# A change to a kernel

A Trainium2 kernel in Tile for eight cores. Each change is traced through the code before it is run; then its result is given, and at the end why.

## The inputs

From the reference program:

~~~python
D_MODEL = 1024
BATCH = 1
SEQ = 256
DEPTH = 2
GRID_W = 64
CTX_LEN = 256
HEAD_DIM = D_MODEL // 16
FNET_GROUPS = 4
FNET_GROUP_DIM = D_MODEL // 8
FNET_WIDTH = FNET_GROUPS * FNET_GROUP_DIM
RET_HEADS = 4
RET_QK_DIM = HEAD_DIM
RET_V_DIM = 2 * HEAD_DIM
RET_CHUNK = 128
EVEN_SPLITS = (FNET_WIDTH,
               FNET_WIDTH + RET_HEADS * RET_QK_DIM,
               FNET_WIDTH + 2 * RET_HEADS * RET_QK_DIM,
               FNET_WIDTH + 2 * RET_HEADS * RET_QK_DIM + RET_HEADS * RET_V_DIM)
EVEN_IN_WIDTH = FNET_WIDTH + 2 * RET_HEADS * RET_QK_DIM + 2 * RET_HEADS * RET_V_DIM
EVEN_OUT_WIDTH = FNET_WIDTH + RET_HEADS * RET_V_DIM
DIFF_HEADS = 8
DIFF_V_DIM = 2 * HEAD_DIM
ODD_IN_WIDTH = 3 * DIFF_HEADS * 2 * HEAD_DIM
ODD_OUT_WIDTH = DIFF_HEADS * DIFF_V_DIM
Q_BLOCK = 128
ROPE_BASE = 10000.0
FFN_DIM = 256 * ((8 * D_MODEL // 3 + 255) // 256)
N_EXPERTS = 8
TOP_K = 2
EXPERT_DIM = 7 * D_MODEL // 2
N_MOD = 6
EPS = 1e-6
~~~

The reference program's inputs, by name, type and shape, before any split over the cores:

~~~text
x: bfloat16 [1, 256, 1024]
c: bfloat16 [1, 1024]
ctx: bfloat16 [1, 256, 1024]
c_ctx: bfloat16 [1024]
w_mod: bfloat16 [2, 1024, 6144]
b_mod: bfloat16 [2, 6144]
w_in_even: bfloat16 [1, 1024, 2048]
w_out_even: bfloat16 [1, 1024, 1024]
ret_decay_fwd: bfloat16 [1, 4]
ret_decay_bwd: bfloat16 [1, 4]
ffn_w1: bfloat16 [1, 1024, 2816]
ffn_w3: bfloat16 [1, 1024, 2816]
ffn_w2: bfloat16 [1, 2816, 1024]
w_in_odd: bfloat16 [1, 1024, 3072]
w_out_odd: bfloat16 [1, 1024, 1024]
q_norm_gain: bfloat16 [1, 64]
k_norm_gain: bfloat16 [1, 64]
lambda_q1: bfloat16 [1, 64]
lambda_k1: bfloat16 [1, 64]
lambda_q2: bfloat16 [1, 64]
lambda_k2: bfloat16 [1, 64]
subln_gain: bfloat16 [1, 128]
w_router: bfloat16 [1, 1024, 8]
moe_w1: bfloat16 [1, 8, 1024, 3584]
moe_w3: bfloat16 [1, 8, 1024, 3584]
moe_w2: bfloat16 [1, 8, 3584, 1024]
~~~

## The kernel

This version passes the check below. Parts that the changes do not touch are left out, as marked.

~~~python
import numpy as np
import ml_dtypes
import concourse.bass as bass
from concourse import mybir
BF = mybir.dt.bfloat16
F32 = mybir.dt.float32
HF = mybir.dt.float16
I32 = mybir.dt.int32
ACT = mybir.ActivationFunctionType
OP = mybir.AluOpType
AX = mybir.AxisListType
G8 = [list(range(8))]
ALL = ("core_a", "core_b", "hbm")
EPS = 1e-6
LAM_INIT = 0.8 - 0.6 * float(np.exp(-0.3 * 1))
def input_shard_spec():
    return {
        "w_mod": (None, None, ALL),
# ... lines 19 to 21 left out
        "ffn_w3": (None, None, ALL),
# ... lines 23 to 60 left out
def kernel(tc, ins, outs):
    nc = tc.nc
    pid = nc.partition_id()
    head = pid // 2
    role = pid % 2
# ... lines 66 to 73 left out
    class Block:
        def __init__(self, outs_, n):
            self.cm = tc.collective(replica_groups=G8, shared_outs=outs_, sems=n)
            self.cc = self.cm.__enter__()
            self.left = list(self.cc.sems)
        def send(self, out, in_, **pat):
            r_ = self.left.pop(0)
            inc = self.cc.remote_dma_broadcast_einops(out, in_, remote_sem=r_, **pat)
            self.cc.wait_inc(r_, inc, acquire=[out])
        def gather(self, out, in_):
            self.send(out, in_, repeat="R p f -> S p R f")
        def shuffle(self, out, in_):
            self.send(out, in_, rearrange="R p S f -> S p R f")
        def end(self):
            self.cm.__exit__(None, None, None)
    def allgather(out, in_):
# ... lines 90 to 92 left out
    V, P = nc.vector, nc.gpsimd
# ... lines 94 to 101 left out
    S, T = InOrder(nc.scalar), InOrder(nc.tensor)
    SILU, LNEXP = "silu_and_others", "natural_log_exp_and_others"
    D_ = nc.sync.dma_start
    def gate(after, loads):
        for out, in_ in loads:
            i = D_(out=out, in_=in_)
            tc.add_manual_dep(i.ins, after.ins.name, mybir.DependencyInfo(mybir.DependencyClass.Sync, mybir.DependencyReason.DATA), reason="load window")
    with tc.sbuf_pool(name="keep", bufs=1) as keep, tc.sbuf_pool(name="moe13", bufs=1) as m13:
        kt = lambda ap: ap.rearrange("(kt p) n -> p kt n", p=128)
# ... lines 111 to 113 left out
        identb = bft[:, 0:128]
        upper = bft[:, 128:256]
        identf = fpt[:]
        rel = bft[:, 1536:2048]
        iota = bft[:, 2048:2304]
        onesb = keep.tile([128, 128], BF, name="onesb")
        V.memset(onesb[:], 1.0)
        identh = keep.tile([128, 128], HF, name="identh")
        epsb = keep.tile([128, 1], F32, name="epsb")
        V.memset(epsb[:], EPS)
        mods = keep.tile([128, 2, 8, 12], F32, name="mods")
        own = keep.tile([128, 2, 6, 2], F32, name="own")
        xT = keep.tile([128, 512], F32, name="xT")
# ... lines 127 to 138 left out
        for e, w, nme in ((0, mw1, "moe_w1"), (0, mw3, "moe_w3"), (1, mw1, "moe_w1")):
            src = kt(ins[nme][0, e])
            for k in range(8):
                resident.append((w[e][:, k:k + 1, :], src[:, k:k + 1, :]))
        def take(n):
            return [resident.pop(0) for _ in range(min(n, len(resident)))]
        def modview(l):
            return mods[:, l].rearrange("p r (t s) -> p (r t) s", s=2).rearrange("p (j d) s -> p j d s", j=6)
# ... lines 147 to 149 left out
        with tc.sbuf_pool(name="early", bufs=1) as E, tc.psum_pool(name="pse", bufs=1) as PS:
            NB = {"tr": 2, "mm": 4, "st": 1}
            def ps(tag, shape=[128, 512], dt=F32):
                return PS.tile(shape, dt, tag=tag, bufs=NB[tag], name=tag)
            we = kt(ins["w_in_even"][0])
            cc16 = E.tile([16, 128], BF, name="cc16")
            bm = E.tile([1, 2, 768], BF, name="bm", tag="bq")
            xn = E.tile([128, 4, 1024], BF, name="xn", tag="A")
            wm0 = E.tile([128, 8, 768], BF, name="wm0", tag="wm")
            wi = E.tile([128, 8, 512], BF, name="wi", tag="wi")
            dec = E.tile([128, 2], BF, name="dec")
            D_(out=xn[:, 0:2, :], in_=ins["ctx"][0].rearrange("(t p) d -> p t d", p=128))
            D_(out=bft[:, 0:128], in_=bft_d[:, 0:128])
            D_(out=xn[:, 2:4, :], in_=ins["x"][0].rearrange("(t p) d -> p t d", p=128))
            D_(out=cc16[0:8, :], in_=ins["c_ctx"].rearrange("(k p) -> k p", p=128))
            D_(out=cc16[8:16, :], in_=ins["c"].rearrange("o (k p) -> (o k) p", p=128))
            wmd = kt(ins["w_mod"][0])
            for i, nme in enumerate(("ret_decay_fwd", "ret_decay_bwd")):
                D_(out=dec[:, i:i + 1], in_=ins[nme][0:1, bass.ds(head, 1)].partition_broadcast(128))
            D_(out=wm0[:, :, 0:384], in_=wmd[:, :, 0:384])
            D_(out=bft[:, 1536:2048], in_=bft_d[:, 1536:2048])
            D_(out=wm0[:, :, 384:768], in_=wmd[:, :, 384:768])
            D_(out=bm[:], in_=ins["b_mod"].rearrange("(o l) n -> o l n", o=1))
            D_(out=ropet[:], in_=role_d[bass.ds(role, 1)].rearrange("o p f -> p (o f)"))
            D_(out=wi[:, :, 192:256], in_=we[:, :, bass.ds(head * 64 + 768, 64)])
            D_(out=wi[:, :, 256:384], in_=we[:, :, bass.ds(head * 128 + 1024, 128)])
            lamv = E.tile([128, 4, 64], BF, name="lamv")
            gains = E.tile([128, 2, 64], BF, name="gains")
            subg = E.tile([128, 1], BF, name="subg")
            rope1 = E.tile([128, 256], F32, name="rope1")
            wo = E.tile([128, 8, 128], BF, name="wo", tag="wo")
            fw1 = E.tile([128, 8, 352], BF, name="fw1", tag="fw1")
            fw3 = E.tile([128, 8, 352], BF, name="fw3", tag="fw3")
            fw2 = E.tile([128, 3, 1024], BF, name="fw2", tag="fw2")
# ... lines 184 to 189 stand in the diff
                        (wi[:, :, 384:512], we[:, :, bass.ds(head * 128 + 1536, 128)]),
                        (bft[:, 128:1536], bft_d[:, 128:1536])] + loads_1()
# ... lines 192 to 198 stand in the diff
            def loads_4():
                r = []
                wod = kt(ins["w_in_odd"][0])
                for q in (1, 2, 0):
                    r.append((wi1[:, :, q * 128:(q + 1) * 128], wod[:, :, bass.ds(pid * 128 + q * 1024, 128)]))
                r.append((wo1[:], kt(ins["w_out_odd"][0])))
                return r
            def loads_5():
                r = [(wr[:], kt(ins["w_router"][0])), (rope1[:], role_d[1, :, 0:256]),
                     (gains[:, 0, :], ins["q_norm_gain"][0:1, :].partition_broadcast(128)),
                     (gains[:, 1, :], ins["k_norm_gain"][0:1, :].partition_broadcast(128)),
                     (subg[:], ins["subln_gain"].rearrange("o d -> d o"))]
                for q, nme in enumerate(("lambda_q1", "lambda_k1", "lambda_q2", "lambda_k2")):
                    r.append((lamv[:, q, :], ins[nme][0:1, :].partition_broadcast(128)))
# ... lines 213 to 216 left out
            def warm(n, then=None):
                for j in range(n):
                    m = T.matmul(scr[:], lhsT=zer[:, 0:128], rhs=zer[:], start=True, stop=True)
                    if j == 1 and then:
                        then(m)
            S.preload_act_table_set(LNEXP)
            O_ = InOrder(V)
            warm(13)
            mhalf = E.tile([128, 2], F32, name="mhalf")
            V.memset(mhalf[:], -0.5)
            csl = E.tile([128, 2, 8], HF, name="csl")
            cf = E.tile([128, 3, 16], F32, name="cf")
            def silu_c():
                cps = ps("tr", [128, 16], BF)
                T.transpose(cps[:], cc16[:], identb[0:16, 0:16])
                O_.tensor_copy(cf[:, 0], cps[:])
                O_.tensor_scalar(out=cf[:, 1], in0=cps[:], scalar1=-1.0, scalar2=80.0, op0=OP.mult, op1=OP.min)
                S.activation(out=cf[:, 1], in_=cf[:, 1], func=ACT.Exp)
                yield
# ... lines 236 to 244 stand in the diff
                    T.matmul(mp[:, 2 * t:2 * t + 2], lhsT=bm[0:1, l, t * 128:(t + 1) * 128], rhs=onesb[0:1, 0:2],
# ... lines 246 to 259 stand in the diff
            junk = E.tile([128, 1024], BF, name="junk", tag="junk")
            junkv = E.tile([128, 1024], BF, name="junkv", tag="u", bufs=2)
            xc = E.tile([128, 4, 128], BF, name="xc")
            hT = E.tile([128, 8, 512], HF, name="hT", tag="C")
            def square(t):
                if t % 2 == 0:
                    S.activation(out=junk[:], in_=xn[:, t, :], func=ACT.Square, accum_out=ss0[:, t:t + 1])
                else:
                    O_.scalar_tensor_tensor(out=junkv[:], in0=xn[:, t, :], scalar=1.0, in1=xn[:, t, :], op0=OP.mult, op1=OP.mult, accum_out=ss0[:, t:t + 1])
            def scale(t):
                O_.tensor_scalar(out=xs[:, t, :], in0=xn[:, t, :], scalar1=r0[:, t:t + 1], scalar2=None, op0=OP.mult)
            tps = {}
            def turn(h):
                for b in range(2):
                    tp = ps("mm")[:].bitcast(HF).rearrange("p (d i) -> p d i", d=4)
                    for dd in range(4):
                        for t in range(2):
                            T.transpose(tp[:, dd, t * 128:(t + 1) * 128], xs[:, 2 * h + t, (b * 4 + dd) * 128:(b * 4 + dd + 1) * 128], identh[:])
                    tps[h, b] = tp
# ... lines 279 to 281 left out
            O_.tensor_copy(identh[:], identb)
# ... lines 283 to 299 left out
            DR = E.tile([128, 2112], F32, name="DR", tag="DR")
            D = DR[:, 0:1024].rearrange("p (t i) -> p t i", t=4)
            relq = DR[:, 1024:2048].rearrange("p (t i) -> p t i", t=2)
            O_.tensor_copy(decf[:], dec[:])
            O_.tensor_scalar(out=nab[:], in0=decf[:], scalar1=-1.0, scalar2=None, op0=OP.mult)
            O_.tensor_tensor(out=nab[:], in0=nab[:], in1=decf[:], op=OP.min)
            S.activation(out=nab[:], in_=nab[:], func=ACT.Exp)
            S.activation(out=nab[:], in_=nab[:], func=ACT.Ln, bias=1.0)
            O_.tensor_copy(xc[:], xn[:, :, bass.ds(pid * 128, 128)])
            O_.scalar_tensor_tensor(out=lg[:], in0=decf[:], scalar=0.0, in1=nab[:], op0=OP.min, op1=OP.subtract)
            O_.tensor_scalar(out=relp[:], in0=rel, scalar1=0.0, scalar2=lg[:, 0:1], op0=OP.max, op1=OP.mult)
            O_.tensor_scalar(out=reln[:], in0=rel, scalar1=0.0, scalar2=lg[:, 1:2], op0=OP.min, op1=OP.mult)
            O_.tensor_scalar(out=relq[:, 0], in0=rel, scalar1=256.0, scalar2=lg[:, 0:1], op0=OP.add, op1=OP.mult)
            O_.tensor_tensor(out=relp[:], in0=relp[:], in1=reln[:], op=OP.subtract)
# ... lines 314 to 330 stand in the diff
                        d = b * 4 + dd
                        sl, src = hT[:, d, s * 256:(s + 1) * 256], tps[s, b][:, dd, :]
                        if b == 0:
                            O_.tensor_scalar(out=sl, in0=src, scalar1=mv0[:, 1, d, s:s + 1], scalar2=mv0[:, 0, d, s:s + 1],
                                             op0=OP.mult, op1=OP.add)
# ... lines 336 to 344 stand in the diff
            v_sb = E.tile([128, 4, 128], BF, name="v_sb", tag="v1")
            for t in range(2):
                pp = ps("mm")
                for k in range(8):
                    T.matmul(pp[:, 0:192], lhsT=hT[:, k, t * 128:(t + 1) * 128], rhs=wi[:, k, 192:384], start=(k == 0), stop=(k == 7))
                S.copy(kc[:, t, :], pp[:, 0:64])
                S.copy(v_sb[:, t, :], pp[:, 64:192])
            for t in range(2):
                pp = ps("mm")
# ... lines 354 to 376 stand in the diff
                    T.matmul(up[:, q * 256:(q + 1) * 256], lhsT=f_sb[:, k, :], rhs=bft[:, 256 + k * 512 + q * 256:256 + k * 512 + (q + 1) * 256],
                             start=(k == 0), stop=(k == 1))
            qkp = ps("tr", [64, 6, 128], BF)
            qkT = E.tile([64, 768], BF, name="qkT", tag="qkT")
            for t in range(2):
# ... lines 382 to 406 stand in the diff
            op_ = ps("mm")
            for a in range(4):
                T.matmul(op_[:, 0:256], lhsT=v_sb[:, a, :], rhs=SD[:, a, :], start=(a == 0), stop=(a == 3))
# ... lines 410 to 468 stand in the diff
            hid = E.tile([128, 2, 3, 256], BF, name="hid")
            rbs, zs = {}, {}
            def ffn_r(s, loads):
                sm, i = sums_of(s, evYf[:, s], f"sm{s}")
# ... lines 473 to 483 stand in the diff
                S.copy(rb[:], rbp[:])
                rbs[s] = rb
            def ffn13(s, a, loads=None):
                o, n = HT[a]
                z = ps("mm")
                for i, w in enumerate((fw1, fw3)):
                    for k in range(8):
                        m = T.matmul(z[0:n, i * 256:(i + 1) * 256], lhsT=w[:, k, o:o + n], rhs=evY[:, s, k, 0:256], start=(k == 0), stop=(k == 7))
                        if loads and i == 0 and k == 0:
                            gate(m, loads)
                zs[s, a] = z
            def ffn_act(s, a):
                o, n = HT[a]
# ... lines 497 to 506 stand in the diff
                    z = ps("mm")
                    for dd in range(2):
                        for a, (o, n) in enumerate(HT):
                            T.matmul(z[:, dd * 256:(dd + 1) * 256], lhsT=fw2[0:n, a, (d + dd) * 128:(d + dd + 1) * 128], rhs=hid[0:n, s, a, :],
# ... lines 511 to 517 stand in the diff
            payZf = E.tile([128, 2, 132], F32, name="payZ", tag="payY")
            payZ = payZf[:].bitcast(HF)
            evZf = E.tile([128, 2, 8, 132], F32, name="evZ", tag="DR")
            evZ = evZf[:].bitcast(HF)
            def x2(s):
                xp = ps("mm")
                for rr in range(8):
# ... lines 525 to 537 stand in the diff
            ffn_act(0, 0)
            ffn_act(0, 1)
            ffn13(0, 2)
            ffn_act(0, 2)
            ffn13(1, 0)
            ffn_r(1, None)
# ... lines 544 to 554 stand in the diff
            O_.tensor_copy(shr[:], mv1[:, 0])
            bq = E.tile([128, 2, 384], F32, name="bq", tag="bq")
            for s in range(2):
                c0 = 128 if s == 0 else 0
                b2 = ps("mm")
                for k in range(8):
                    T.matmul(b2[:, c0:384], lhsT=shr[:, k, s:s + 1].to_broadcast([128, 128]), rhs=wi1[:, k, c0:384], start=(k == 0), stop=(k == 7))
# ... lines 562 to 568 stand in the diff
            cc4 = rope1[:, 0:128].rearrange("p (t c) -> p t c", t=2).unsqueeze(2).to_broadcast([128, 2, 2, 64])
            ss4 = rope1[:, 128:256].rearrange("p (t c) -> p t c", t=2).unsqueeze(2).to_broadcast([128, 2, 2, 64])
            O_.tensor_tensor(out=ccg[:], in0=cc4, in1=gain4, op=OP.mult)
            for h in range(2):
                O_.tensor_tensor(out=ssg[:, :, :, h * 32:(h + 1) * 32], in0=ss4[:, :, :, h * 32:(h + 1) * 32],
                                in1=gain4[:, :, :, (1 - h) * 32:(2 - h) * 32], op=OP.mult)
            x2(1)
            blk.end()
            warm(3)
            v1 = E.tile([128, 4, 128], BF, name="v1", tag="v1")
            qkT1 = E.tile([128, 1024], HF, name="qkT1", tag="qkT")
            def rnat(s):
                sm, _ = sums_of(s, evZf[:, s], f"sm{s}")
                r = E.tile([128, 2], F32, tag=f"rn{s}", name="rn")
                rsq(r[:], sm[:], 1024)
                return r
            fa = E.tile([128, 5, 256], F32, name="fa", tag="fw1")
            fbb = E.tile([128, 5, 256], F32, name="fbb", tag="fw3")
# ... lines 587 to 589 left out
            for t in range(2):
                z = ps("mm")
                for k in range(8):
                    T.matmul(z[:, 0:256], lhsT=evZ[:, 0, k, t * 128:(t + 1) * 128], rhs=wi1[:, k, 128:384], start=(k == 0), stop=(k == 7))
                V.scalar_tensor_tensor(out=uc[:, t].rearrange("p m d -> p (m d)"), in0=z[:, 0:128], scalar=rc[:, t:t + 1], in1=bq[:, 0, 128:256], op0=OP.mult, op1=OP.add)
                V.scalar_tensor_tensor(out=v1[:, t, :], in0=z[:, 128:256], scalar=rc[:, t:t + 1], in1=bq[:, 0, 256:384], op0=OP.mult, op1=OP.add)
            warm(3)
            def norm_a(u, usq, uss):
                S.activation(out=usq, in_=u.rearrange("p a m d -> p (a m d)"), func=ACT.Square)
                V.tensor_reduce(out=uss, in_=usq.rearrange("p (a d) -> p a d", a=4), axis=AX.X, op=OP.add)
                rsq(uss, uss, 64)
            def norm_b(u, uss):
                uf = u.rearrange("p a m d -> p (a m) d")
                V.tensor_tensor(out=uf, in0=uf, in1=uss.unsqueeze(2).to_broadcast([128, 4, 64]), op=OP.mult)
            uss = E.tile([128, 3, 4], F32, name="uss")
            unc = E.tile([128, 2, 2, 64], HF, name="unc")
            norm_a(uc, fa[:, 1], uss[:, 2])
            norm_b(uc, uss[:, 2])
            V.tensor_tensor(out=unc[:], in0=uc, in1=gains[:, 1, :].unsqueeze(1).unsqueeze(1).to_broadcast([128, 2, 2, 64]), op=OP.mult)
            rl_ = rnat(1)
            ul, zl = [r4(fa[:, 2 + t]) for t in range(2)], []
            for t in range(2):
                z = ps("mm")
                zl.append(z)
                for k in range(8):
                    m = T.matmul(z[:, 0:384], lhsT=evZ[:, 1, k, t * 128:(t + 1) * 128], rhs=wi1[:, k, :], start=(k == 0), stop=(k == 7))
                    if t == 0 and k == 0:
                        gate(m, take(13))
                V.scalar_tensor_tensor(out=fa[:, 2 + t], in0=z[:, 0:256], scalar=rl_[:, t:t + 1], in1=bq[:, 1, 0:256], op0=OP.mult, op1=OP.add)
                norm_a(ul[t], (fa[:, 4], fbb[:, 4])[t], uss[:, t])
            tq = ps("tr", [128, 2, 128], HF)
            for t in range(2):
                T.transpose(tq[:, t, :], unc[:, t].rearrange("p m d -> p (m d)"), identh[:])
            S.copy(qkT1[:, 256:512], tq[:].rearrange("p a b -> p (a b)"))
            warm(4)
            qkv_ = qkT1[:].rearrange("p (b c) -> p b c", c=512)
            for t in range(2):
                norm_b(ul[t], uss[:, t])
                w1_, w2_ = r4(fbb[:, 2 * t]), r4(fbb[:, 2 * t + 1])
                V.tensor_tensor(out=w1_, in0=ul[t], in1=ccg[:, t].unsqueeze(2).to_broadcast([128, 2, 2, 64]), op=OP.mult)
                for h in range(2):
                    V.tensor_tensor(out=w2_[:, :, :, h * 32:(h + 1) * 32], in0=ul[t][:, :, :, (1 - h) * 32:(2 - h) * 32],
                                    in1=ssg[:, t, :, h * 32:(h + 1) * 32].unsqueeze(2).to_broadcast([128, 2, 2, 32]), op=OP.mult)
                un = E.tile([128, 2, 2, 64], HF, tag="t1", bufs=2, name="un")
                V.tensor_tensor(out=un[:], in0=w1_, in1=w2_, op=OP.add)
                tq = ps("tr", [128, 2, 128], HF)
                for a in range(2):
                    T.transpose(tq[:, a, :], un[:, a].rearrange("p m d -> p (m d)"), identh[:])
                S.copy(qkv_[:, :, t * 128:(t + 1) * 128], tq[:])
                if t == 0:
                    warm(3)
            for t in range(2):
                V.scalar_tensor_tensor(out=v1[:, 2 + t, :], in0=zl[t][:, 256:384], scalar=rl_[:, t:t + 1], in1=bq[:, 1, 256:384], op0=OP.mult, op1=OP.add)
            lp = E.tile([128, 2, 64], F32, name="lp", tag="qk")
            O_.tensor_tensor(out=lp[:], in0=lamv[:, 0:4:2, :], in1=lamv[:, 1:4:2, :], op=OP.mult)
            lsum = E.tile([128, 2], F32, name="lsum")
            O_.tensor_reduce(out=lsum[:], in_=lp[:], axis=AX.X, op=OP.add)
            S.activation(out=lsum[:], in_=lsum[:], func=ACT.Exp)
            O_.scalar_tensor_tensor(out=nlam[:], in0=lsum[:, 1:2], scalar=-LAM_INIT, in1=lsum[:, 0:1], op0=OP.add, op1=OP.subtract)
# ... lines 649 to 654 left out
            for t in range(2):
                for m in range(2):
                    z = ps("mm")
                    T.matmul(z[:], lhsT=qkT1[m * 64:(m + 1) * 64, t * 128:(t + 1) * 128], rhs=qkT1[m * 64:(m + 1) * 64, 256:768], start=True, stop=True)
                    O_.tensor_reduce(out=stt[:, t, m:m + 1], in_=z[:], axis=AX.X, op=OP.max)
# ... lines 660 to 664 left out
            for t in range(2):
                oo = ps("mm", [128, 2, 128], F32)
                oos.append(oo)
                for m in range(2):
                    tp = ps("tr", [128, 4, 128], BF)
                    for a in range(4):
                        T.transpose(tp[:, a, :], Pe[:, t, m, a * 128:(a + 1) * 128], identb)
                    V.tensor_copy(PT[:, t, m], tp[:])
# ... lines 673 to 677 left out
            for t in range(2):
                oo = oos[t]
                o1 = E.tile([128, 128], F32, tag="t2", bufs=2, name="o1")
                V.tensor_scalar(out=o1[:], in0=oo[:, 0, :], scalar1=stt[:, t, 6:7], scalar2=None, op0=OP.mult)
                V.scalar_tensor_tensor(out=o1[:], in0=oo[:, 1, :], scalar=stt[:, t, 7:8], in1=o1[:], op0=OP.mult, op1=OP.add)
                S.activation(out=sq[:, t, 0:128], in_=o1[:], func=ACT.Square, accum_out=stt[:, t, 8:9])
                rsq(stt[:, t, 9:10], stt[:, t, 8:9], 128)
                on = E.tile([128, 128], BF, tag=f"on{t}", name="on")
                V.tensor_scalar(out=on[:], in0=o1[:], scalar1=stt[:, t, 9:10], scalar2=None, op0=OP.mult)
                to = ps("tr", [128, 128], BF)
                T.transpose(to[:], on[:], identb)
                V.tensor_scalar(out=pay5[:, t * 128:(t + 1) * 128], in0=to[:], scalar1=sgf[:], scalar2=None, op0=OP.mult)
            ev5 = E.tile([128, 8, 256], BF, name="ev5", tag="C")
            V.tensor_copy(shm[:].unsqueeze(2), mv1[:, 3, :, 1:2])
# ... lines 692 to 694 left out
            V.tensor_scalar(out=dg5[:], in0=identb, scalar1=own[:, 1, 5, 1:2], scalar2=None, op0=OP.mult)
            allgather(ev5[:], pay5[:])
            warm(4, lambda m: gate(m, take(3)))
            lbp = ps("st", [128, 16], F32)
# ... lines 699 to 701 left out
            warm(2)
            xp = ps("mm")
            for k in range(8):
                T.matmul(xp[:, 0:256], lhsT=wo1[:, k, :], rhs=ev5[:, k, :], start=(k == 0), stop=(k == 7))
            O_.scalar_tensor_tensor(out=x3T[:], in0=xp[:, 0:256], scalar=own[:, 1, 2, 1:2], in1=xT[:, 256:512], op0=OP.mult, op1=OP.add)
            y3 = E.tile([128, 256], F32, name="y3", tag="sgy")
            y3b = E.tile([128, 256], BF, name="y3b", tag="pay1b")
            V.tensor_scalar(out=y3b[:], in0=x3T[:], scalar1=own[:, 1, 4, 1:2], scalar2=None, op0=OP.mult)
            S.activation(out=y3[:], in_=x3T[:], func=ACT.Copy, scale=own[:, 1, 4, 1:2])
            S.activation(out=sq[:, 0], in_=x3T[:], func=ACT.Square)
            wrf = E.tile([128, 8], F32, name="wrf")
            O_.tensor_copy(wrf[:].unsqueeze(1), wr[:, bass.ds(pid, 1), :])
            ty = ps("tr", [128, 256], BF)
            for t in range(2):
                T.transpose(ty[:, t * 128:(t + 1) * 128], y3b[:, t * 128:(t + 1) * 128], identb)
            V.tensor_copy(payX[:, 0:256], ty[:])
            stp = ps("st", [128, 32], F32)
            for t in range(2):
                T.matmul(stp[:, t * 9:t * 9 + 8], lhsT=y3[:, t * 128:(t + 1) * 128], rhs=wrf[:], start=True, stop=True)
                T.matmul(stp[:, t * 9 + 8:t * 9 + 9], lhsT=sq[:, 0, t * 128:(t + 1) * 128], rhs=onesb[:, 0:1], start=True, stop=True)
            O_.tensor_copy(payXf[:, 128:146], stp[:, 0:18])
        with tc.sbuf_pool(name="late", bufs=1, reuse_waits="tile") as L, tc.psum_pool(name="psl", bufs=1) as PL:
            mw2 = [L.tile([128, 14, 1024], BF, name="mw2_0", tag="mw2_0")]
            mw3.append(L.tile([128, 8, 1792], BF, name="mw3_1", tag="mw3_1"))
            src3 = kt(ins["moe_w3"][0, 1])
            def w2_loads(e):
                src = kt(ins["moe_w2"][0, e])
                return [(mw2[e][:, :, c:c + 256], src[:, :, c:c + 256]) for c in range(0, 1024, 256)]
# ... lines 730 to 737 left out
            def stl(dt=F32, shape=[128, 512]):
                return PL.tile(shape, dt, tag="st", bufs=1, name="st")
            mvl = modview(1)
            evXf = L.tile([128, 8, 146], F32, name="evX", tag="evX")
            evX = evXf[:].bitcast(BF)
            allgather(evXf[:], payXf[:])
            zer = keep_zer
            def warm(n):
                for _ in range(n):
                    T.matmul(yt[0][:], lhsT=zer[:, 0:128], rhs=zer[:], start=True, stop=True)
# ... lines 748 to 752 left out
            i = V.tensor_reduce(out=lg2[:], in_=evXf[:, :, 128:146].rearrange("p r f -> p f r"), axis=AX.X, op=OP.add)
            gate(i, resident + w2_loads(0) + [(mw3[1][:, :, c:c + 256], src3[:, :, c:c + 256]) for c in range(0, 1792, 256)])
            lgv = lg2[:].rearrange("p (t c) -> p t c", t=2)
            r3 = L.tile([128, 2], F32, name="r3")
            S.activation(out=r3[:].unsqueeze(2), in_=lgv[:, :, 8:9], func=ACT.Ln, scale=1.0 / 1024, bias=epsb[:])
# ... lines 758 to 765 left out
            for t in range(2):
                V.scalar_tensor_tensor(out=logit[:, t], in0=lgv[:, t, 0:8], scalar=r3[:, t:t + 1], in1=lb[:], op0=OP.mult, op1=OP.add)
            for t in range(2):
                V.max(out=m8[:, t], in_=logit[:, t])
            for t in range(2):
                V.tensor_scalar(out=selb[:, t], in0=logit[:, t, bass.ds(head * 2, 2)], scalar1=m8[:, t, 1:2], scalar2=None, op0=OP.is_ge)
# ... lines 772 to 782 left out
            T.matmul(posp[:, 2:4], lhsT=onesb[:], rhs=selb[:, 0], start=False, stop=True)
            T.matmul(posp[:, 4:6], lhsT=onesb[:], rhs=selb[:, 0], start=True, stop=False)
            T.matmul(posp[:, 4:6], lhsT=onesb[:], rhs=selb[:, 1], start=False, stop=True)
# ... lines 786 to 790 left out
            O_.scalar_tensor_tensor(out=cnti[:], in0=cntf[:, 1:2], scalar=512.0, in1=cntf[:, 0:1], op0=OP.mult, op1=OP.add)
# ... lines 792 to 804 left out
            warm(4)
# ... lines 806 to 822 left out
            def gather_e(e):
                for d in range(0, 8, 2):
# ... lines 825 to 829 left out
                    for dd in range(2):
                        h_, z_, b_ = he[d // 2 % 2][:, e, d // 4 * 2 + dd, :], z[:, dd * 256:(dd + 1) * 256], shm[:, d + dd:d + dd + 1]
                        if d // 2 % 2 == 0:
                            O_.tensor_scalar(out=h_.shape_from_register(rv_[e]), in0=z_.shape_from_register(rv_[e]), scalar1=b_, scalar2=None, op0=OP.add)
# ... lines 834 to 837 left out
            V.tensor_scalar(out=sm2[:, 4:6], in0=sm2[:, 2:4], scalar1=1.0, scalar2=None, op0=OP.add)
            V.reciprocal(sm2[:, 6:8], sm2[:, 4:6])
            V.tensor_tensor(out=gato[:], in0=gat[:, :, bass.ds(head * 2, 2)], in1=sm2[:, 6:8].unsqueeze(2).to_broadcast([128, 2, 2]), op=OP.mult)
# ... lines 841 to 843 left out
            def gate_t(e):
                gp2 = stl(BF, [128, 2, 256])
                for st in range(2):
                    for t in range(2):
                        T.transpose(gp2[:, st, t * 128:(t + 1) * 128], Pg[:, e, t, st * 128:(st + 1) * 128], identb)
# ... lines 849 to 855 left out
            def move(j, dst, src):
                if j % 2:
                    S.copy(dst, src)
                else:
                    O_.tensor_copy(dst, src)
# ... lines 861 to 869 left out
            def turn_pair(e, j):
                y = yt[2 + j % 2]
                for dd in range(2):
                    for st in range(2):
                        o_, i_ = y[:, st * 256 + dd * 128:st * 256 + (dd + 1) * 128], identb
                        if st:
                            o_, i_ = o_.shape_from_register(rt_[4 + e]), i_.shape_from_register(rt_[4 + e])
                        T.matmul(o_, lhsT=yT[e, j][:, dd * 256 + st * 128:dd * 256 + (st + 1) * 128], rhs=i_, start=True, stop=True)
                move(j + 1, Y[:, e, :, j * 256:(j + 1) * 256], y[:].rearrange("p (s c) -> p s c", s=2))
            def combine_pair(j):
                z = znext()
                for dd in range(2):
                    d = 2 * j + dd
                    for i, (st, e) in enumerate(((0, 0), (1, 0), (1, 1), (0, 1))):
                        zz, gg = z[:, dd * 256:(dd + 1) * 256], G[:, e, st, :]
                        if st:
                            zz, gg = zz.shape_from_register(rt_[2 + e]), gg.shape_from_register(rt_[2 + e])
                        T.matmul(zz, lhsT=Y[:, e, st, d * 128:(d + 1) * 128], rhs=gg, start=(i == 0), stop=(i == 3))
                move(j, mo[:, :, 2 * j:2 * j + 2, :].rearrange("p t a b -> p a t b"), z[:].rearrange("p (a t b) -> p a t b", a=2, t=2))
            for e in range(2):
                for o in range(14):
# ... lines 891 to 895 left out
                    sl = sl2[o % 3]
                    S.activation(out=sl[:].shape_from_register(ra_[e]), in_=z[:, 0:256].shape_from_register(ra_[e]), func=ACT.Silu)
                    O_.tensor_tensor(out=hm[:, e, o, :], in0=z[:, 256:512], in1=sl[:], op=OP.mult)
# ... lines 899 to 902 left out
                if e == 0:
# ... lines 904 to 907 left out
                    for t in range(2):
                        T.transpose(xt_[:, t * 128:(t + 1) * 128], x3T[:, t * 128:(t + 1) * 128], identf)
# ... lines 910 to 926 left out
            blk = Block([mr[:, 0], mr[:, 1], evo[:, 0], evo[:, 1]], 4)
            for t in range(2):
                blk.shuffle(mr[:, t], mo[:, t])
            for t in range(2):
# ... lines 931 to 933 left out
                V.tensor_tensor(out=po[:, t], in0=xo[:, 0:128], in1=x3n[:, t * 128:(t + 1) * 128], op=OP.add)
                blk.gather(evo[:, t], po[:, t])
            blk.end()
            for t in range(2):
                nc.sync.dma_start(out=outs[0][0, t * 128:(t + 1) * 128, :].rearrange("p (r f) -> p r f", r=8), in_=evo[:, t])
~~~

## The check

Each version is built for the chip and then run in the instruction-level simulator with its race detector on. The run must end, and the outputs must be finite and agree with the reference within bounds. A version can fail by a data race, a semaphore race, a deadlock, NaN or inf, wrong values, a read of memory that it has not written, or a refusal by the build. The simulator fills memory that was never written with NaN and refuses most reads of bytes that still belong to an earlier tile. Tile gives a tile its slot at its first write; tiles of one tag take their slots in the order in which the code first writes them, while other ready work may be reordered; a deadlock over slots is found when the kernel is built.

## Change 1, to the kernel above

~~~diff
--- before.py
+++ after.py
@@ -184,6 +184,7 @@
             wm1 = E.tile([128, 8, 768], BF, name="wm1", tag="wm")
             wi1 = E.tile([128, 8, 384], BF, name="wi1", tag="wi")
             wo1 = E.tile([128, 8, 128], BF, name="wo1", tag="wo")
+            wm1d = kt(ins["w_mod"][1])
             def loads_0():
                 return [(wi[:, :, 128:192], we[:, :, bass.ds(head * 64 + 512, 64)]),
                         (wi[:, :, 0:128], we[:, :, bass.ds(head * 128, 128)]),
@@ -192,7 +193,8 @@
             def loads_1():
                 return [(wo[:], kt(ins["w_out_even"][0])),
                         (fw1[:], kt(ins["ffn_w1"][0])),
-                        (fw3[:], kt(ins["ffn_w3"][0]))]
+                        (fw3[:], kt(ins["ffn_w3"][0])),
+                        (wm1[:, :, 0:384], wm1d[:, :, 0:384])]
             def loads_2():
                 return [(fw2[:, 0:2, :], kt(ins["ffn_w2"][0, 0:256])),
                         (fw2[0:96, 2, :], ins["ffn_w2"][0, 256:352]), (bft[:, 2048:2304], bft_d[:, 2048:2304])] + loads_5()
@@ -236,9 +238,11 @@
                 O_.tensor_scalar(out=cf[:, 1], in0=cf[:, 1], scalar1=1.0, scalar2=None, op0=OP.add)
                 O_.reciprocal(cf[:, 2], cf[:, 1])
                 O_.tensor_tensor(out=csl[:].rearrange("p s k -> p (s k)"), in0=cf[:, 0], in1=cf[:, 2], op=OP.mult)
-            def mod_layer(l, wm, loads=None, gather=None):
+            def mod_send(l, wm, gather, between=0):
                 mp = ps("st")
                 for t in range(6):
+                    if t == 3:
+                        warm(between)
                     for k in range(8):
                         T.matmul(mp[:, 2 * t:2 * t + 2], lhsT=wm[:, k, t * 128:(t + 1) * 128], rhs=csl[:, :, k],
                                  start=(k == 0), stop=False)
@@ -246,14 +250,15 @@
                              start=False, stop=True)
                 mine = E.tile([128, 12], F32, name=f"mmine{l}")
                 i = O_.tensor_copy(mine[:], mp[:, 0:12])
-                (gather or allgather)(mods[:, l], mine[:])
-                if loads is not None:
-                    gate(i, loads)
+                gather(mods[:, l], mine[:])
+                return i
+            def mod_done(l):
                 mv = modview(l)
                 for j in (1, 4):
-                    V.tensor_scalar(out=mv[:, j], in0=mv[:, j], scalar1=1.0, scalar2=None, op0=OP.add)
-                V.tensor_copy(own[:, l].unsqueeze(2), mv[:, :, bass.ds(pid, 1), :])
+                    O_.tensor_scalar(out=mv[:, j], in0=mv[:, j], scalar1=1.0, scalar2=None, op0=OP.add)
                 return mv
+            def mod_own(l):
+                O_.tensor_copy(own[:, l].unsqueeze(2), modview(l)[:, :, bass.ds(pid, 1), :])
             ss0 = E.tile([128, 4], F32, name="ss0")
             r0 = E.tile([128, 4], F32, name="r0")
             xs = E.tile([128, 4, 1024], HF, name="xs", tag="B")
@@ -314,17 +319,18 @@
             S.activation(out=relq[:, 0], in_=relq[:, 0], func=ACT.Exp, bias=ropet[:, 257:258])
             O_.tensor_scalar(out=reln[:], in0=rel, scalar1=-256.0, scalar2=lg[:, 1:2], op0=OP.add, op1=OP.mult)
             S.activation(out=D[:, 2:4].rearrange("p t i -> p (t i)"), in_=relp[:], func=ACT.Exp, bias=ropet[:, 256:257])
-            mv0 = mod_layer(0, wm0, loads_0())
+            gate(mod_send(0, wm0, allgather, 2), loads_0())
             S.activation(out=relq[:, 1], in_=reln[:], func=ACT.Exp, scale=-1.0, bias=ropet[:, 257:258])
             ev1 = E.tile([128, 2, 8, 256], BF, name="ev1", tag="A")
             ev1a, ev1b = ev1[:, 0], ev1[:, 1]
             evYf = E.tile([128, 2, 8, 132], F32, name="evY", tag="B")
             evY = evYf[:].bitcast(HF)
-            blk = Block([ev1a, ev1b, evYf[:, 0], evYf[:, 1]], 4)
+            blk = Block([ev1a, ev1b, evYf[:, 0], evYf[:, 1], mods[:, 1]], 5)
             tp = ps("tr", [128, 512], BF)
             for t in range(4):
                 T.transpose(tp[:, t * 128:(t + 1) * 128], xc[:, t, :], identb)
-            warm(5)
+            warm(8)
+            mv0 = mod_done(0)
             for s in range(2):
                 for dd in range(4):
                     for b in range(2):
@@ -336,9 +342,7 @@
                         else:
                             S.activation(out=sl, in_=src, func=ACT.Identity, scale=mv0[:, 1, d, s:s + 1],
                                          bias=mv0[:, 0, d, s:s + 1])
-            V.tensor_copy(xT[:], tp[:])
-            V.tensor_copy(identf, identb)
-            V.tensor_tensor(out=D[:, 0:2].rearrange("p t i -> p (t i)"), in0=relq[:, 0], in1=relq[:, 1], op=OP.add)
+            O_.tensor_tensor(out=D[:, 0:2].rearrange("p t i -> p (t i)"), in0=relq[:, 0], in1=relq[:, 1], op=OP.add)
             f_sb = E.tile([128, 2, 128], BF, name="f_sb")
             qk = E.tile([128, 2, 2, 64], BF, name="qk", tag="qk")
             kc = E.tile([128, 2, 64], BF, name="kc")
@@ -354,23 +358,21 @@
                 for k in range(8):
                     T.matmul(pp[:, 0:384], lhsT=hT[:, k, bass.ds(role * 256 + t * 128, 128)], rhs=wi[:, k, 0:384],
                              start=(k == 0), stop=(k == 7))
-                S.copy(f_sb[:, t, :], pp[:, 0:128])
-                S.copy(v_sb[:, 2 + t, :], pp[:, 256:384])
                 src = pp[:, 128:256].rearrange("p (a c) -> p a c", a=2)
                 t1 = E.tile([128, 2, 64], F32, name="t1", tag="t1", bufs=2)
                 t2 = E.tile([128, 2, 64], F32, name="t2", tag="t2", bufs=2)
                 cct = ropet[:, t * 64:(t + 1) * 64].unsqueeze(1).to_broadcast([128, 2, 64])
-                V.tensor_tensor(out=t1[:], in0=src, in1=cct, op=OP.mult)
+                O_.tensor_tensor(out=t1[:], in0=src, in1=cct, op=OP.mult)
                 for hlf in range(2):
                     sst = ropet[:, 128 + t * 64 + hlf * 32:128 + t * 64 + (hlf + 1) * 32].unsqueeze(1).to_broadcast([128, 2, 32])
-                    V.tensor_tensor(out=t2[:, :, hlf * 32:(hlf + 1) * 32], in0=src[:, :, (1 - hlf) * 32:(2 - hlf) * 32], in1=sst, op=OP.mult)
-                V.tensor_tensor(out=qk[:, t], in0=t1[:], in1=t2[:], op=OP.add)
+                    O_.tensor_tensor(out=t2[:, :, hlf * 32:(hlf + 1) * 32], in0=src[:, :, (1 - hlf) * 32:(2 - hlf) * 32], in1=sst, op=OP.mult)
+                O_.tensor_tensor(out=qk[:, t], in0=t1[:], in1=t2[:], op=OP.add)
+                S.copy(f_sb[:, t, :], pp[:, 0:128])
+                S.copy(v_sb[:, 2 + t, :], pp[:, 256:384])
             gp = ps("mm")
             for k in range(8):
                 T.matmul(gp[:, 0:256], lhsT=wi[:, k, 384:512], rhs=hT[:, k, bass.ds(role * 256, 256)], start=(k == 0), stop=(k == 7))
             sg = E.tile([128, 256], F32, name="sg", tag="sgy")
-            sge = E.tile([128, 256], F32, name="sge", tag="rb1")
-            V.tensor_scalar(out=sge[:], in0=gp[:, 0:256], scalar1=-1.0, scalar2=80.0, op0=OP.mult, op1=OP.min)
             up = ps("mm")
             for q in range(2):
                 for k in range(2):
@@ -382,25 +384,27 @@
                 T.transpose(qkp[:, t, :], qk[:, t, 0, :], identb)
                 T.transpose(qkp[:, 2 + t, :], kc[:, t, :], identb)
                 T.transpose(qkp[:, 4 + t, :], qk[:, t, 1, :], identb)
-            V.tensor_copy(qkT[:], qkp[:].rearrange("p a b -> p (a b)"))
+            O_.tensor_copy(qkT[:], qkp[:].rearrange("p a b -> p (a b)"))
+            sge = E.tile([128, 256], F32, name="sge", tag="rb1")
+            O_.tensor_scalar(out=sge[:], in0=gp[:, 0:256], scalar1=-1.0, scalar2=80.0, op0=OP.mult, op1=OP.min)
             usb = E.tile([128, 512], BF, name="usb")
             S.copy(usb[:], up[:])
             S.activation(out=sge[:], in_=sge[:], func=ACT.Exp)
             S.activation(out=sge[:], in_=sge[:], func=ACT.Ln, bias=1.0)
             S.activation(out=sge[:], in_=sge[:], func=ACT.Exp, scale=-1.0)
-            V.tensor_tensor(out=sg[:], in0=gp[:, 0:256], in1=sge[:], op=OP.mult)
             SD = E.tile([128, 4, 256], BF, name="SD", tag="SD")
             for hh in range(2):
                 sp = ps("mm")
                 for a in range(2):
                     T.matmul(sp[:, a * 256:(a + 1) * 256], lhsT=qkT[:, 256 + (2 * hh + a) * 128:256 + (2 * hh + a + 1) * 128],
                              rhs=qkT[:, 0:256], start=True, stop=True)
-                V.tensor_tensor(out=SD[:, 2 * hh:2 * hh + 2].rearrange("p a b -> p (a b)"), in0=sp[:],
+                O_.tensor_tensor(out=SD[:, 2 * hh:2 * hh + 2].rearrange("p a b -> p (a b)"), in0=sp[:],
                                 in1=D[:, 2 * hh:2 * hh + 2].rearrange("p a b -> p (a b)"), op=OP.mult)
             yp = ps("mm")
             for q in range(2):
                 T.matmul(yp[:, 0:256], lhsT=bft[:, 1280 + q * 128:1280 + (q + 1) * 128], rhs=usb[:, q * 256:(q + 1) * 256],
                          start=(q == 0), stop=(q == 1))
+            O_.tensor_tensor(out=sg[:], in0=gp[:, 0:256], in1=sge[:], op=OP.mult)
             pay1a = E.tile([128, 256], BF, name="pay1a", tag="pay1a")
             S.copy(pay1a[:], yp[:, 0:256])
             blk.gather(ev1a, pay1a[:])
@@ -410,59 +414,66 @@
             sqo = E.tile([128, 256], BF, name="sqo")
             S.activation(out=sqo[:], in_=op_[:, 0:256], func=ACT.Square)
             og = E.tile([128, 256], F32, name="og", tag="rb0")
-            V.tensor_tensor(out=og[:], in0=op_[:, 0:256], in1=sg[:], op=OP.mult)
+            O_.tensor_tensor(out=og[:], in0=op_[:, 0:256], in1=sg[:], op=OP.mult)
             sqp = ps("mm")
             T.matmul(sqp[:, 0:256], lhsT=onesb[:], rhs=sqo[:], start=True, stop=True)
             rso = E.tile([128, 256], F32, name="rso", tag="rb1")
             rsq(rso[:], sqp[:, 0:256], 128)
             pay1b = E.tile([128, 256], BF, name="pay1b", tag="pay1b")
-            V.tensor_tensor(out=pay1b[:], in0=og[:], in1=rso[:], op=OP.mult)
+            O_.tensor_tensor(out=pay1b[:], in0=og[:], in1=rso[:], op=OP.mult)
             S.preload_act_table_set(SILU)
             blk.gather(ev1b, pay1b[:])
-            warm(4)
-            payYf = E.tile([128, 2, 132], F32, name="payY", tag="payY")
-            payY = payYf[:].bitcast(HF)
-            sq = E.tile([128, 2, 256], BF, name="sq")
-            def finish_x(l, j, s, xsl, sums, y_bf):
-                V.tensor_scalar(out=y_bf, in0=xsl, scalar1=own[:, l, j, s:s + 1], scalar2=None, op0=OP.mult)
-                S.activation(out=sq[:, s], in_=xsl, func=ACT.Square)
-                stp = ps("st", [128, 16], F32)
-                for t in range(2):
-                    T.matmul(stp[:, t:t + 1], lhsT=sq[:, s, t * 128:(t + 1) * 128], rhs=onesb[:, 0:1], start=True, stop=True)
-                V.tensor_copy(sums, stp[:, 0:2])
-            xps = [ps("mm"), ps("mm")]
-            for s in range(2):
-                V.memset(payYf[:, s, 130:132], 0.0)
-                for m in range(4):
-                    i = T.matmul(xps[s][:, 0:256], lhsT=wo[:, m, :], rhs=ev1a[:, 2 * m + s, :], start=(m == 0), stop=False)
-                    if s == 0 and m == 0:
-                        gate(i, loads_2())
-            for s in range(2):
-                for m in range(4):
-                    T.matmul(xps[s][:, 0:256], lhsT=wo[:, 4 + m, :], rhs=ev1b[:, 2 * m + s, :], start=False, stop=(m == 3))
-            for s in range(2):
-                xsl = xT[:, s * 256:(s + 1) * 256]
-                O_.scalar_tensor_tensor(out=xsl, in0=xps[s][:, 0:256], scalar=own[:, 0, 2, s:s + 1], in1=xsl, op0=OP.mult, op1=OP.add)
-                finish_x(0, 4, s, xsl, payYf[:, s, 128:130], payY[:, s, 0:256])
-                blk.gather(evYf[:, s], payYf[:, s])
-            blk.end()
+            mod_own(0)
+            O_.tensor_copy(xT[:], tp[:])
+            O_.tensor_copy(identf, identb)
             HT = ((0, 128), (128, 128), (256, 96))
             shb = E.tile([128, 8, 2], BF, name="shb")
-            V.tensor_copy(shb[:], mv0[:, 3])
+            O_.tensor_copy(shb[:], mv0[:, 3])
             bp = ps("st", [128, 16], F32)
             for i, w in enumerate((fw1, fw3)):
                 for a, (o, n) in enumerate(HT):
                     c0 = (i * 3 + a) * 2
                     for k in range(8):
                         T.matmul(bp[0:n, c0:c0 + 2], lhsT=w[:, k, o:o + n], rhs=shb[:, k, :], start=(k == 0), stop=(k == 7))
-            warm(5)
             fb = E.tile([128, 2, 3, 2], F32, name="fb")
             for i in range(2):
-                V.tensor_copy(fb[:, i, 0:2, :], bp[:, i * 6:i * 6 + 4].rearrange("p (a s) -> p a s", a=2))
-                V.tensor_copy(fb[0:96, i, 2, :], bp[0:96, i * 6 + 4:i * 6 + 6])
+                O_.tensor_copy(fb[:, i, 0:2, :], bp[:, i * 6:i * 6 + 4].rearrange("p (a s) -> p a s", a=2))
+                O_.tensor_copy(fb[0:96, i, 2, :], bp[0:96, i * 6 + 4:i * 6 + 6])
+            payYf = E.tile([128, 2, 132], F32, name="payY", tag="payY")
+            payY = payYf[:].bitcast(HF)
+            sq = E.tile([128, 2, 256], BF, name="sq")
+            def finish_x(l, j, s, xp, pay):
+                xsl = xT[:, s * 256:(s + 1) * 256]
+                jg = 2 if j == 4 else 5
+                O_.scalar_tensor_tensor(out=xsl, in0=xp, scalar=own[:, 0, jg, s:s + 1], in1=xsl, op0=OP.mult, op1=OP.add)
+                S.activation(out=sq[:, s], in_=xsl, func=ACT.Square)
+                O_.tensor_scalar(out=pay[:].bitcast(HF)[:, s, 0:256], in0=xsl, scalar1=own[:, l, j, s:s + 1], scalar2=None, op0=OP.mult)
+                stp = ps("st", [128, 16], F32)
+                for t in range(2):
+                    T.matmul(stp[:, t:t + 1], lhsT=sq[:, s, t * 128:(t + 1) * 128], rhs=onesb[:, 0:1], start=True, stop=True)
+                return stp
+            def send_x(s, stp, pay, ev):
+                O_.tensor_copy(pay[:, s, 128:130], stp[:, 0:2])
+                blk.gather(ev[:, s], pay[:, s])
+            xps = [ps("mm"), ps("mm")]
+            for s in range(2):
+                O_.memset(payYf[:, s, 130:132], 0.0)
+                for m in range(4):
+                    i = T.matmul(xps[s][:, 0:256], lhsT=wo[:, m, :], rhs=ev1a[:, 2 * m + s, :], start=(m == 0), stop=False)
+                    if s == 0 and m == 0:
+                        gate(i, [(wm1[:, :, 384:768], wm1d[:, :, 384:768])])
+            for s in range(2):
+                for m in range(4):
+                    T.matmul(xps[s][:, 0:256], lhsT=wo[:, 4 + m, :], rhs=ev1b[:, 2 * m + s, :], start=False, stop=(m == 3))
+            s0 = finish_x(0, 4, 0, xps[0][:, 0:256], payYf)
+            send_x(0, s0, payYf, evYf)
+            s1 = finish_x(0, 4, 1, xps[1][:, 0:256], payYf)
+            send_x(1, s1, payYf, evYf)
+            mod_send(1, wm1, blk.gather)
+            blk.end()
             def sums_of(s, evy, tag):
                 sm = E.tile([128, 2], F32, tag=tag, name="sm")
-                i = V.tensor_reduce(out=sm[:], in_=evy[:, :, 128:130].rearrange("p r f -> p f r"), axis=AX.X, op=OP.add)
+                i = O_.tensor_reduce(out=sm[:], in_=evy[:, :, 128:130].rearrange("p r f -> p f r"), axis=AX.X, op=OP.add)
                 return sm, i
             fo = E.tile([128, 2, 8, 256], BF, name="fo", tag="A")
             fr = E.tile([128, 2, 8, 256], BF, name="fr", tag="C")
@@ -473,11 +484,11 @@
                 if loads:
                     gate(i, loads)
                 r = E.tile([128, 2], F32, tag=f"rn{s}", name="rn")
-                V.tensor_scalar(out=sm[:], in0=sm[:], scalar1=1.0 / 1024, scalar2=EPS, op0=OP.mult, op1=OP.add)
+                O_.tensor_scalar(out=sm[:], in0=sm[:], scalar1=1.0 / 1024, scalar2=EPS, op0=OP.mult, op1=OP.add)
                 P.tensor_tensor(out=r[:], in0=sm[:], in1=mhalf[:], op=OP.pow)
                 dg = E.tile([128, 2, 128], BF, tag=f"dg{s}", name="dg")
                 for t in range(2):
-                    V.tensor_scalar(out=dg[:, t, :], in0=identb, scalar1=r[:, t:t + 1], scalar2=None, op0=OP.mult)
+                    O_.tensor_scalar(out=dg[:, t, :], in0=identb, scalar1=r[:, t:t + 1], scalar2=None, op0=OP.mult)
                 rbp = ps("tr", [128, 256], F32)
                 T.matmul(rbp[:], lhsT=onesb[:], rhs=dg[:].rearrange("p a b -> p (a b)"), start=True, stop=True)
                 rb = E.tile([128, 256], F32, tag=f"rb{s}", name="rb")
@@ -497,10 +508,10 @@
                 z, rb = zs[s, a], rbs[s]
                 u = E.tile([128, 2, 256], F32, tag="u", bufs=2, name="u")
                 for i in range(2):
-                    V.tensor_tensor(out=u[0:n, i], in0=z[0:n, i * 256:(i + 1) * 256], in1=rb[0:n, :], op=OP.mult)
+                    O_.tensor_tensor(out=u[0:n, i], in0=z[0:n, i * 256:(i + 1) * 256], in1=rb[0:n, :], op=OP.mult)
                 sl = E.tile([128, 256], F32, tag="sl", bufs=2, name="sl")
                 S.activation(out=sl[0:n, :], in_=u[0:n, 0], func=ACT.Silu, bias=fb[0:n, 0, a, s:s + 1])
-                V.scalar_tensor_tensor(out=hid[0:n, s, a, :], in0=u[0:n, 1], scalar=fb[0:n, 1, a, s:s + 1], in1=sl[0:n, :],
+                O_.scalar_tensor_tensor(out=hid[0:n, s, a, :], in0=u[0:n, 1], scalar=fb[0:n, 1, a, s:s + 1], in1=sl[0:n, :],
                                        op0=OP.add, op1=OP.mult)
             def ffn2(s):
                 for d in range(0, 8, 2):
@@ -511,7 +522,7 @@
                                      start=(a == 0), stop=(a == 2))
                     dst = fo[:, s, d:d + 2, :].rearrange("p a b -> p (a b)")
                     if d % 4 == 0:
-                        V.tensor_copy(dst, z[:])
+                        O_.tensor_copy(dst, z[:])
                     else:
                         S.copy(dst, z[:])
                 blk.shuffle(fr[:, s], fo[:, s])
@@ -525,13 +536,10 @@
                     m = T.matmul(xp[:, 0:256], lhsT=identb, rhs=fr[:, s, rr, :], start=(rr == 0), stop=(rr == 7))
                     if s == 1 and rr == 0:
                         gate(m, take(1))
-                xsl = xT[:, s * 256:(s + 1) * 256]
-                O_.scalar_tensor_tensor(out=xsl, in0=xp[:, 0:256], scalar=own[:, 0, 5, s:s + 1], in1=xsl, op0=OP.mult, op1=OP.add)
-                V.memset(payZf[:, s, 130:132], 0.0)
-                finish_x(1, 1, s, xsl, payZf[:, s, 128:130], payZ[:, s, 0:256])
-                blk.gather(evZf[:, s], payZf[:, s])
-            loads_3 = [(wm1[:], kt(ins["w_mod"][1]))] + loads_4()
-            blk = Block([fr[:, 0], mods[:, 1], evZf[:, 0], fr[:, 1], evZf[:, 1]], 5)
+                O_.memset(payZf[:, s, 130:132], 0.0)
+                send_x(s, finish_x(1, 1, s, xp[:, 0:256], payZf), payZf, evZf)
+            loads_3 = loads_2() + loads_4()
+            blk = Block([fr[:, 0], evZf[:, 0], fr[:, 1], evZf[:, 1]], 4)
             ffn13(0, 0, loads_3)
             ffn_r(0, None)
             ffn13(0, 1)
@@ -544,11 +552,12 @@
             ffn2(0)
             ffn_act(1, 0)
             ffn13(1, 1)
-            mv1 = mod_layer(1, wm1, take(3), blk.gather)
             ffn_act(1, 1)
-            ffn13(1, 2)
+            ffn13(1, 2, take(2))
+            mv1 = mod_done(1)
+            mod_own(1)
+            x2(0)
             ffn_act(1, 2)
-            x2(0)
             ffn2(1)
             S.preload_act_table_set(LNEXP)
             shr = E.tile([128, 8, 2], HF, name="shr")
@@ -562,7 +571,7 @@
                 if s == 0:
                     S.copy(bq[:, s, c0:384], b2[:, c0:384])
                 else:
-                    V.tensor_copy(bq[:, s, c0:384], b2[:, c0:384])
+                    O_.tensor_copy(bq[:, s, c0:384], b2[:, c0:384])
             ccg = E.tile([128, 2, 2, 64], F32, name="ccg")
             ssg = E.tile([128, 2, 2, 64], F32, name="ssg")
             gain4 = gains[:].unsqueeze(1).to_broadcast([128, 2, 2, 64])
~~~

### Trace

1. The hunks in order.
 - wm1d: a name for `kt(ins["w_mod"][1])`.
 - `loads_1`: gains `wm1[:, :, 0:384]` (tag "wm").
 - `mod_layer` is split into `mod_send` (PSUM tag "st", optional `warm`), `mod_done` (mods) and `mod_own` (own).
 - First block: 5 semaphores, with `mods[:, 1]` as an output.
 - The xT and identf copies from `tp` (tag "tr") move down.
 - Rope, sge, sg, SD, og and pay1b go from V to `O_`; sge and sg come later (tags "rb1", "sgy", "mm").
 - bp/fb move before xps; `finish_x` is split; `send_x` is new; mod 1 is sent in the first block.
 - ffn ops move to `O_`; `loads_2` moves to the ffn13(0,0) gate.
 - Second block: 4 semaphores; x2(0) goes before ffn_act(1,2); the take counts change.

2. wm1: who writes it before it is read, and can its slot jam? wm0 and wm1 share "wm", which has one slot. The first write of wm1 is in `loads_0()`, gated on the `mine` copy of layer 0, which follows all 48 weight matmuls on wm0. So the slot is free by then. Columns 384:768 are gated on the first xps matmul, and `mod_send(1, ...)` is traced after that matmul on the in-order T. Tiles t=0..2 read columns 0..383 and t=3..5 read 384..767; both loads are writers that Tile orders. The gate depends on nothing from mod_send(1), so no cycle arises. wm1d is bound before loads_1 is called.

3. mod_send by hand. At t=0, k=0..7 start at k=0 and the bm matmul stops; t=3 calls `warm(2)` in layer 0 and `warm(0)` in layer 1. The warm matmuls write `scr`, not `mp`, and at that point the group of t=2 has already stopped. The Trainium skill's PSUM page says a first matmul clears the bits of its bank; the data of columns 0..5 stay, and nothing adds to them later. Columns 10:12 close at t=5, and the copy takes 0:12.

4. Semaphores. First block: `self.left.pop(0)` is called for ev1a, ev1b, evY[0], evY[1], then mods[1] through `mod_send(1, wm1, blk.gather)`: five pops, five semaphores. Second block: fr[0] in ffn2(0), evZ[0] in x2(0), fr[1] in ffn2(1), evZ[1] in x2(1): four pops, four semaphores. Within its block each send owns its semaphore, so no increment of one send of the block can meet the wait of another. The order of use equals the order of the declared list in both blocks.

5. mods and own. Could mods[0] be altered while peers write mods[1]? `mod_done(0)` runs after the block opens but touches only `mods[:, 0]`, which the earlier allgather filled; the remote writes go to `mods[:, 1]`, a disjoint range of 8*12*4 = 384 bytes. `mod_own(0)` precedes the first finish_x, where own[0,2] and own[0,4] are read. `mod_own(1)` precedes x2(0), which reads own[:, 1, 1]. The +1 on j=1 and 4 happens once per layer, before mod_own. The values are unchanged.

6. Longer life of tp: does "tr", with two slots, jam? After tp comes only qkp, before `O_.tensor_copy(xT[:], tp[:])`. They fill two slots; qkp is freed by the qkT copy, tp by the xT copy. The next "tr" tile is rbp in ffn_r(0), later on T. No third tile asks in between, and the name tp is not rebound at this level.

7. Longer life of gp on "mm", four slots. The four turn tiles free once hT is written; pp takes four, then gp, up, sp0, sp1. Four are live only if nothing drains: up is drained by usb, sp0 and sp1 by SD. yp asks for a fifth. If it must wait for gp, the release is `O_.tensor_tensor(out=sg[:], ...)`, traced after yp. Is there a cycle? sg waits for sge (S: usb, Exp, Ln, Exp) and for the SD products, which wait for sp matmuls ahead of yp on T. None waits for yp, and pay1a sits after those S ops. The chain ends whichever slot is taken.

8. "rb1" and the rest. sge is written first after the qkT copy; rso takes "rb1" after sg has read sge. og ("rb0") reads sg after it is written. sg reads one PSUM operand (gp) and one in SBUF, within the PSUM page's rule of one PSUM tensor input for VectorE. finish_x likewise: xp in PSUM, xsl in SBUF.

9. "st" has one slot: mp0, bp, stp(s=0), stp(s=1), mp1. bp is drained by four fb copies on `O_`, traced before xps. s0 is copied by send_x(0) before finish_x(1) is traced, so stp(s=1) waits on an `O_` op that depends only on earlier T work. mp1 waits on the second send_x copy. Had both finish_x calls come before both sends, the second stp would have hung behind the first; the printed order is finish, send, finish, send. No knot.

10. finish_x arguments. j=4 gives jg=2, j=1 gives jg=5, with `own[:, 0, jg]`: the old gates 2 and 5. `pay[:].bitcast(HF)[:, s, 0:256]` covers fp32 columns 0..127; the sums take 128:130, the memset 130:132. All 132 columns sent are written. The HF write is into SBUF.

11. Moved loads. fw2, rope1, gains, subg, lamv, wr and iota now load behind ffn13(0,0). Printed readers: ffn2(0) for fw2, ccg and later for rope1, gains, lamv and wr, all traced after the gate. Readers of subg and iota lie in lines left out after 648, past the gate too.

12. x2(0) before ffn_act(1,2). T: z(1,2) and xp hold two "mm" slots; z(1,1) is freed by ffn_act(1,1). fr[0] was sent by ffn2(0) on each core before any core reaches x2(0), so `O_` stalls but never on a peer that waits in turn. fo[1] is untouched until ffn2(1). payZ waits for payY, read by sends of the closed block.

13. V to `O_`. The chain follows trace order; data edges also run forward, and the slot edges were tested in steps 6, 7 and 9. The wrapper's own lines are left out; its memset is the one new method name, while returned instructions were already used from it by `gate`.

14. Forecast: no fault found in the printed lines. The riskiest new access is the mods[1] broadcast inside the first block; it closes by its own fifth semaphore and by mod_done(1) coming after `blk.end()`. Second is the late read of gp, closed by step 7. What remains is a slot or collective effect in unprinted lines. A pass is expected.

Verdict before the run: it passes the check (chance of passing: 82 in 100).

### Result

The version passed the check.

## Why change 1 passed

A near version read memory that it had not written, or went out of bounds:

~~~text
concourse.bass_interp.WorkerFailure: Worker process crashed during simulation: 1 (exit code 1), 2 (exit code 1), 3 (exit code 1), 4 (exit code 1), 5 (exit code 1), 6 (exit code 1), 7 (exit code 1), 8 (exit code 1)
Worker 1 raised RuntimeError: Attempt to read data for sbuf tensor own_116 (id: 13) accessed memory that's uninitialized
(The other workers' errors are in this exception's `raised`, and on stderr.)
~~~

From that version to this one:

~~~diff
--- before.py
+++ after.py
@@ -555,4 +555,6 @@
             ffn_act(1, 1)
             ffn13(1, 2, take(2))
+            mv1 = mod_done(1)
+            mod_own(1)
             x2(0)
             ffn_act(1, 2)
@@ -560,6 +562,4 @@
             S.preload_act_table_set(LNEXP)
             shr = E.tile([128, 8, 2], HF, name="shr")
-            mv1 = mod_done(1)
-            mod_own(1)
             O_.tensor_copy(shr[:], mv1[:, 0])
             bq = E.tile([128, 2, 384], F32, name="bq", tag="bq")
~~~

The place most easily broken is `own[:, 1]`. `mod_send(1, wm1, blk.gather)` only sends into `mods[:, 1]`; `own` gets its layer 1 values solely from `mod_own(1)`. In `x2(0)`, `finish_x(1, 1, s, ...)` reads `scalar1=own[:, l, j, s:s + 1]`, that is `own[:, 1, 1, 0:1]`. In this version `mv1 = mod_done(1)` and `mod_own(1)` stand directly before `x2(0)`, so the write is traced first and the read depends on it.

The near version differs only in having those two lines after `S.preload_act_table_set(LNEXP)`, behind `x2(0)` and `ffn2(1)`. Its run stopped with "sbuf tensor own_116 ... accessed memory that's uninitialized". The message names the tensor but not the instruction; the printed lines leave one reader. Between the two places only `x2(0)` reads `own`, and its `own[:, 0, jg]` was filled by `mod_own(0)`, so it is that `tensor_scalar`. The rule comes from the code and the message: a dependency points back to writes already traced, so a later-traced write cannot supply an earlier-traced read, and the simulator refuses the unwritten bytes.

The data behind it is ordered too: `mods[:, 1]` is acquired by the send's `wait_inc`, so `mod_done(1)`, a later reader, waits for the full count. The send has its own fifth semaphore in the first block.

On a chip. No chip run of this version is shown, and a pass in the simulator leaves that open.

The trace in hindsight. The forecast was right. Step 5 decided it: "`mod_own(1)` precedes x2(0), which reads own[:, 1, 1]", exactly what the near version breaks. Step 14 ranks the `mods[:, 1]` broadcast as riskiest and closes it by "coming after `blk.end()`"; the closing line is rather `acquire=[out]` in `send`, which holds `mod_done(1)`. Step 3 says "the bm matmul stops"; `start=False, stop=True` bears that out. Step 4's counts, five and four, recount correctly. Step 8's claim that gp is the one PSUM input holds, since `sge` is an `E.tile`. Steps 11 and 13 rest partly on left-out lines (readers of `subg`, the `InOrder` body). Three side remarks of the trace are wrong, though none carries the forecast. Step 1 has `identf` copied from `tp`; the line is `O_.tensor_copy(identf, identb)`. Step 9 says that with both finishes before both sends the second `stp` "would have hung". By the printed edges it would only wait: the copy of the first `stp` needs only T work traced before the second `stp` and `O_` work that does not read it, the same test that step 7 applies to gp. Step 12 says that every core has sent `fr[0]` "before any core reaches x2(0)"; a core may reach the wait in its `x2(0)` before its peers have sent, but each core's own send is traced before its own `x2(0)`, and that is enough to exclude a cycle. The pass settles step 7's slot doubt on "mm" and step 13's `memset` through the wrapper.

To carry over. When a combined helper is split into send, finish and copy-out parts, check at each call site that the part which writes a buffer is traced before the first helper that reads it, here `mod_own(1)` before `x2(0)`.
